# A change to a kernel

A Trainium2 kernel in raw Bass. Each change is traced through the code before it is run; then its result is given, and at the end why.

## The inputs

From the reference program:

~~~python
D_MODEL = 1024
BATCH = 1
SEQ = 256
DEPTH = 1
GRID_W = 64
CTX_LEN = 256
NORM_EPS = 1e-6
N_MOD = 6
NA_HEADS = 16
NA_HEAD_DIM = 64
NA_WIDTH = NA_HEADS * NA_HEAD_DIM
NA_KH = 8
NA_KW = 16
ROPE_BASE = 10000.0
SSD_WIDTH = 2 * D_MODEL
SSD_HEAD_DIM = 64
SSD_HEADS = SSD_WIDTH // SSD_HEAD_DIM
SSD_GROUPS = 4
SSD_STATE = 128
SSD_CONV = 5
SSD_CHUNK = 128
SSD_XBC = SSD_WIDTH + 2 * SSD_GROUPS * SSD_STATE
N_EXPERTS = 16
EXPERT_FF = 2048
EC_CAPACITY_FACTOR = 2
IN_COLS = 3 * NA_WIDTH + SSD_WIDTH + SSD_XBC + 2 * SSD_HEADS + 2 * D_MODEL
DEPTH_2 = 2
HEAD_DIM = 64
A_HEADS = 4
A_VDIM = 2 * HEAD_DIM
B_HEADS = 8
B_BRANCHES = ((128, 1), (512, 4), (2048, 16))
B_BLOCK = 128
C_HEADS = 16
C_Q_RANK = 384
C_KV_RANK = 256
C_NOPE = 64
C_ROPE = 32
C_VDIM = 64
C_SCALE = (C_NOPE + C_ROPE) ** -0.5
IDX_HEADS = 8
IDX_DIM = 64
IDX_ROPE = 32
TOPK_MAX = 256
Q_BLOCK = 128
D_FF = 4 * D_MODEL
PLE_DIM = 256
ROPE_THETA = 10000.0
EPS = 1e-6
N_EVEN = (DEPTH_2 + 1) // 2
F32 = jnp.float32
def setup_inputs(seed=0):
    out = dict(first_inputs(seed))
    for name, value in second_inputs(seed + 1).items():
        if name != "x":
            out[name + "_2"] = value
    return out
def setup_inputs(seed=0):
    import zlib
    import numpy as np
    out = dict(_drawn_inputs(seed))
    spreads = {}
    factors = {'norm_post_ffn': 3.268,
     'na_rpb': 7.136,
     'ssd_d_skip': 4.442,
     'g_cq_2': 2.743,
     'g_ckv_2': 5.435}
    for name, (base, spread) in spreads.items():
        noise = np.random.default_rng([zlib.crc32(name.encode()), seed]).standard_normal(out[name].shape)
        drawn = base * np.exp(spread * noise) if base else spread * noise
        out[name] = jnp.asarray(drawn.astype(out[name].dtype))
    for name, factor in factors.items():
        out[name] = (out[name] * factor).astype(out[name].dtype)
    return out
~~~

## The kernel

This version passes the check below. Parts that the changes do not touch are left out, as marked.

~~~python
from contextlib import ExitStack
import numpy as np
import concourse.bass as bass
from concourse import mybir
F32 = mybir.dt.float32
F32R = mybir.dt.float32r
ALU = mybir.AluOpType
ACT = mybir.ActivationFunctionType
AX = mybir.AxisListType
P = 128
L = 256
TT = L // P
D = 1024
KT = D // P
EPS = 1e-6
NEG = -1e30
HD = 64
# ... lines 18 to 21 left out
SSD_W, SSD_HEADS, SSD_G, SSD_N, CONV = 2048, 32, 4, 128, 5
GB = SSD_W // SSD_G // P
GH = SSD_HEADS // SSD_G
NE, FF, CAP = 16, 2048, 32
A_HEADS, B_HEADS = 4, 8
C_HEADS, CQ, CKV, CROPE, CNOPE = 16, 384, 256, 32, 64
# ... lines 28 to 31 left out
SKIP0 = 4 * SSD_HEADS + 4 * HD
BIASES = 5
ADA_FIRST, ADA_SET = 4, 4
LAM_INIT = 0.2
# ... lines 36 to 47 left out
def constants():
# ... lines 49 to 76 left out
    turned = np.concatenate([cr[0][:32], cr[1][:32]])
# ... lines 78 to 97 left out
def layouts(v):
# ... lines 99 to 110 left out
    pc = [col(a["b_ada"][0])] + [col(a["norm_" + n][0]) for n in ("pre_mix", "post_mix", "pre_ffn", "post_ffn")]
# ... lines 112 to 127 left out
    bias = np.where(ok[None], a["na_rpb"][0][:, dr, dc], f(NEG)).astype(f)
# ... lines 129 to 132 left out
    for n, c0, c1, kt, width in (("qk", 0, 2 * D, KT, 256), ("v", 2 * D, z0, 4, 512), ("z", z0, x0, KT, 256), ("x", x0, bc0, KT, 256),
                                 ("bc", bc0, dt0, KT, SSD_N), ("dt", dt0, dt0 + 2 * SSD_HEADS, KT, 2 * SSD_HEADS),
                                 ("g", dt0 + 2 * SSD_HEADS, w.shape[1], KT, 256)):
# ... lines 136 to 143 left out
    for n, kt, width in (("mlp_in", KT, 256), ("mlp_out", 4, 512), ("ple_proj", 2, D)):
# ... lines 145 to 163 left out
def build(nc, d, out):
    es = ExitStack()
    with es:
# ... lines 167 to 179 left out
        late = sb("late", [P, 4 * D])
# ... lines 181 to 188 left out
        heads = sb("heads", [P, SKIP0 + SSD_HEADS])
# ... lines 190 to 195 left out
        lam = sb("lam", [P, 8])
        sT = sb("sT", [P, KT, 32 + 2 * (ADA_SET - 1)])
        small = sb("small", [P, 64])
        epsc = sb("epsc", [P, 1])
        bank = [es.enter_context(nc.psum_tensor(f"bank{i}", [P, 512], F32)) for i in range(8)]
# ... lines 201 to 206 left out
        def pc(name, i, n=1):
            return pcol[:, PCOL[name] + i:PCOL[name] + i + n]
        ident, ones = cm("ident"), cm("ones")
# ... lines 210 to 229 left out
        gemm_ready, gemm_freed = sem("gemm_ready"), sem("gemm_freed")
# ... lines 231 to 240 left out
        raw_ready, swap_ready, swap_freed, rope_done = (sem(n) for n in (
            "raw_ready", "swap_ready", "swap_freed", "rope_done"))
        bias_in = [sem(f"bias_in{i}") for i in range(BIASES)]
        att_scores, att_biased, att_exp, att_probs, att_turned, att_copied, att_out, att_stored = (sem(n) for n in (
            "att_scores", "att_biased", "att_exp", "att_probs", "att_turned", "att_copied", "att_out", "att_stored"))
        counts = {}
        def stepper(eng, s):
            def link(ins):
                counts[id(s)] = counts.get(id(s), 0) + 1
                ins.then_inc(s, 1)
                eng.wait_ge(s, counts[id(s)])
# ... lines 252 to 262 left out
        GROUP, groups = {}, 0
# ... lines 264 to 272 left out
        SPLIT = []
# ... lines 274 to 325 left out
        FIRST_EXPERT, EXPERT_KEPT = len(chunks), 8
# ... lines 327 to 372 left out
        def split_upper(act, name):
            c = CHUNK[name]
            act.wait_ge(slot_full[c % SLOTS], slot_count(c))
            act.copy(halves_of(name, ring_parts)[1], halves_of(name, ring)[0]).then_inc(hi_made, 1)
        def split_lower(dve, name):
            lo, hi = halves_of(name, ring_parts)
            dve.wait_ge(hi_made, SPLIT.index(name) + 1)
            dve.tensor_tensor(lo, halves_of(name, ring)[0], hi, ALU.subtract).then_inc(lo_made, 1)
        PIECE = 512
        def split_lower_pool(pool, name):
# ... lines 383 to 386 left out
            for c in range(0, kt * n, PIECE):
                ins = pool.tensor_tensor(lo[:, c:c + PIECE], whole[:, c:c + PIECE], hi[:, c:c + PIECE], ALU.subtract)
            ins.then_inc(lo_made, 1)
# ... lines 390 to 398 left out
        def product3(pe, out, a, b, start, stop):
            pe.matmul(out, a[0], b[0], start=start, stop=False)
            pe.matmul(out, a[0], b[1], start=False, stop=False)
            return pe.matmul(out, a[1], b[0], start=False, stop=stop)
# ... lines 403 to 407 left out
        def feat_groups(pe, name, blocks, rows, t0, t1, first, n_groups, ready=None):
            for i in range(n_groups):
                n, block = first + i, blocks + i
                w = split_chunk(pe, name if name in CHUNK else f"{name}_{block // 2}")
                c = block % 2 * P
                if n >= 4:
                    pe.wait_ge(gemm_freed, n - 3)
                for k in range(KT):
                    if ready is not None and i == 0:
                        ready(pe, k)
# ... lines 418 to 423 stand in the diff
                for i in range(tiles):
                    n = first + i
# ... lines 426 to 432 stand in the diff
                if u == 0:
                    last.then_inc(chunk_used, 1)
        def feat_groups_whole(pe, name, blocks, act, t0, t1, first, n_groups):
            w = slot(name)
            wait_chunk(pe, name)
            kt = chunks[CHUNK[name]][1]
            for i in range(n_groups):
# ... lines 440 to 446 left out
        def token_groups_whole(pe, name, act, tiles, width, first):
# ... lines 448 to 450 left out
            for i in tiles:
# ... lines 452 to 454 left out
                for k in range(kt):
                    last = pe.matmul(bank[n % 4][:, 0:width], act[:, k, i * P:(i + 1) * P], w[:, k, 0:width],
                                     start=k == 0, stop=k == kt - 1)
                last.then_inc(gemm_ready, 1)
        def rows_product(pe, name, rows, before_last):
            for t in range(TT):
                for h in range(2):
# ... lines 462 to 466 left out
                    for k in range(KT):
                        last = pe.matmul(bank[4 + 2 * t + h][:, :], rows[:, k, t * P:(t + 1) * P], w[:, k, :], start=k == 0, stop=k == KT - 1)
                    last.then_inc(rows_ready, 1)
        def rows_product3(pe, name, rows, before_last, made):
# ... lines 471 to 489 left out
        hn_hi, hn_lo = (hn_parts[:, i, 0:KT, :] for i in range(2))
        def root_of_rows(act, halves, junk, c, done, squared=None, first=0):
# ... lines 492 to 502 left out
            act.activation(small[:, c + 3:c + 4], small[:, c + 1:c + 2], ACT.Sqrt, bias=small[:, c + 2:c + 3], scale=1.0 / D).then_inc(done, 1)
# ... lines 504 to 538 left out
        def turned_tile(dve, end, t, mul=None, parts=False, lower=None):
            link = stepper(dve, dve_step)
            lower = hn_lo if lower is None else lower
            for j in range(2):
# ... lines 543 to 545 left out
                if mul is None and parts:
                    hi, lo = (x[:, 4 * j:4 * j + 4, t * P:(t + 1) * P] for x in (hn_hi, gate_lo))
                    link(dve.tensor_copy(hi, src))
                    dve.tensor_tensor(lo, src, hi, ALU.subtract).then_inc(hn_made, 1)
# ... lines 550 to 558 left out
                for k in range(4):
                    i = 4 * j + k
                    ins = dve.scalar_tensor_tensor(lower[:, i, t * P:(t + 1) * P], src[:, k, :], mul[:, i:i + 1],
                                                   hn_hi[:, i, t * P:(t + 1) * P], ALU.mult, ALU.subtract)
                ins.then_inc(hn_made, 1)
# ... lines 564 to 584 left out
        def residual(dve, end, tmp, t):
# ... lines 586 to 590 left out
            for h in range(2):
                x = x_halves[t][h]
                dve.scalar_tensor_tensor(x, tmp[:, 2 * t + h, :], small[:, c:c + 1], x, ALU.mult, ALU.add).then_inc(x_done, 1)
# ... lines 594 to 632 left out
        def first_root(act, i):
            act.wait_ge(sq_done, 2 * i + 2)
            act.activation(small[:, 8 + 2 * i:10 + 2 * i], small[:, 2 * i:2 * i + 2], ACT.Sqrt, bias=epsc[:, :], scale=1.0 / D).then_inc(std_done, 1)
# ... lines 636 to 647 left out
        def upper_rows(act, i, k):
            act.activation(hT_hi[:, k, i * L:(i + 1) * L], (xT, cT)[i][:, k, :], ACT.Identity,
                           bias=(mod, modc)[i][:, k:k + 1], scale=mul1[:, i, k:k + 1]).then_inc(upper_made, 1)
# ... lines 651 to 658 left out
        def ada_act(act):
# ... lines 660 to 664 left out
            for t in range(TT):
                act.activation(xn_x[:, t, :], x_early[:, t, :], ACT.Square, accum_out=small[:, t:t + 1]).then_inc(sq_done, 1)
# ... lines 667 to 669 left out
            act.copy(hi[:, 0:1024], whole[:, 0:1024]).then_inc(first_halves, 1)
            act.copy(hi[:, 1024:2048], whole[:, 1024:2048]).then_inc(hi_made, 1)
# ... lines 672 to 677 left out
        def ctx_square(act, t):
            act.wait_ge(ctx_in, 16)
            act.activation(xn_c[:, t, :], ctx[:, t, :], ACT.Square, accum_out=small[:, 2 + t:3 + t]).then_inc(sq_done, 1)
        def take_ctx(act, g):
            act.wait_ge(tr_ready, 4 + g + 1)
            act.copy(cT[:, 2 * g:2 * g + 2, :], bank[6 + g % 2][:, :].rearrange("p (k l) -> p k l", k=2)).then_inc(ctx_taken, 1)
# ... lines 684 to 688 left out
        def ada_pool(pool):
# ... lines 690 to 692 left out
            for c in range(1024, 2048, PIECE):
                ins = pool.tensor_tensor(lo[:, c:c + PIECE], whole[:, c:c + PIECE], hi[:, c:c + PIECE], ALU.subtract)
            ins.then_inc(first_halves, 1)
# ... lines 696 to 729 left out
        def ada_dve(dve):
            link = stepper(dve, dve_step)
            dve.memset(epsc[:, :], EPS).then_inc(eps_pads_ready, 1)
# ... lines 733 to 745 left out
            dve.tensor_tensor(lo[:, 0:1024], halves_of("q0_0", ring)[0][:, 0:1024], hi[:, 0:1024], ALU.subtract).then_inc(lo_made, 1)
# ... lines 747 to 750 left out
            dve.scalar_tensor_tensor(mul1[:, 0, :], mod[:, 8:16], 1.0, pc("pre_mix", 0, 8), ALU.add, ALU.mult).then_inc(mul1_ready, 1)
# ... lines 752 to 759 left out
            dve.scalar_tensor_tensor(mul1[:, 1, :], modc[:, 8:16], 1.0, pc("pre_mix", 0, 8), ALU.add, ALU.mult).then_inc(mul1_ready, 1)
# ... lines 761 to 791 left out
        def grow_out(copy, eng, i):
            for h in range(2):
                eng.wait_ge(grow_ready, 2 * i + h + 1)
                copy(grow[:, 512 * h:512 * h + 512], bank[4 + h][:, :]).then_inc(grow_in, 1)
        rope_n = {"act": 0, "pe": 0, "dve": 0}
# ... lines 797 to 806 left out
        def rope_act(act, group, extra=None):
# ... lines 808 to 810 left out
            if n >= 2:
                act.wait_ge(rope_done, n - 1)
# ... lines 813 to 816 left out
            act.copy(raw[:, n % 2, :], gemm_bank(group)[:, 0:L]).then_inc(gemm_freed, 1)
# ... lines 818 to 824 left out
        def roped_groups(pe, name, rows, t1, swap, between, ready=None, extra={}):
            n = GROUP[name]
            for b in range(4):
                feat_groups(pe, name, b, rows, 0, t1, n + b, 1, ready if b == 0 else None)
# ... lines 829 to 832 left out
            between()
            rope_pe(pe, n + 3, swap)
        def rope_dve(dve, cos, sin, outs):
            link = stepper(dve, dve_step)
            n = rope_n["dve"]
            rope_n["dve"] += 1
            dve.wait_ge(swap_ready, n + 1)
            if n:
                dve.wait_ge(rope_done, n)
# ... lines 842 to 844 left out
            for i, (dst, p0, p1) in enumerate(outs):
                ins = dve.tensor_tensor(dst, rp[p0:p1, 0, :], rp[p0:p1, 1, :], ALU.add)
                if i < len(outs) - 1:
                    link(ins)
            ins.then_inc(rope_done, 1)
        AHEAD, TURN = 3, 4
        SCORES = (0, 1, 2, 7)
        SOFT = 4
        stat = sb("stat", [P, 3, SOFT])
        LEAST, TOTAL, SHARE = range(3)
        counted = {"sets": 0, "units": 0, "values": 0}
        class Attention:
            def __init__(self, units, parts, width, bias, scale, s, pr, turned, turned_banks, score_banks=SCORES):
                self.score_banks = score_banks
                self.units, self.parts, self.width, self.bias = units, parts, width, bias
                self.scale, self.s, self.pr, self.turned, self.turned_banks = scale, s, pr, turned, turned_banks
                self.sets, self.first = counted["sets"], counted["units"]
                counted["sets"] += units * parts
                counted["units"] += units
            def turned_bank(self, u):
                return bank[self.turned_banks[u % len(self.turned_banks)]]
            def score_bank(self, i):
# ... lines 867 to 897 stand in the diff
                A.before_bias(dve, i)
                u, w = i // A.parts, A.width(i // A.parts)
# ... lines 900 to 911 stand in the diff
                elif i % 2 == 0:
# ... lines 913 to 956 stand in the diff
            blk, qt, side = unit(u)
            return 2 * blk + side
        def head_values(A, v, PT, heads, causal, first, store, banks=(4, 5)):
            def value(pe, u):
                blk, qt, side = unit(u)
                if qt == 0 or side == 0:
                    return
                pe.wait_ge(att_copied, A.first + u + 1)
                if blk >= len(banks):
                    pe.wait_ge(att_stored, first // 2 + blk - len(banks) + 1)
                n = A.width(u) // P
                for k in range(n):
                    q0 = P if causal and k == 1 else 0
                    for s in range(2):
                        h = 2 * blk + s
                        last = pe.matmul(bank[banks[blk % len(banks)]][64 * s:64 * s + 64, q0:L], v[:, k, HD * h:HD * h + HD], PT[:, h % 3, k, q0:L],
                                         start=k == 0, stop=k == n - 1)
                last.then_inc(att_out, 1)
            def after(dve, u):
                blk, qt, side = unit(u)
                if qt == 0 or side == 0:
                    return
                dve.wait_ge(att_out, first // 2 + blk + 1)
                dve.tensor_copy(store(blk), bank[banks[blk % len(banks)]][:, 0:L]).then_inc(att_stored, 1)
            def turned_free(act, u):
                h = head_of(u)
                if h >= 3:
                    act.wait_ge(att_out, first // 2 + (h - 3) // 2 + 1)
            counted["values"] += heads
            return value, after, turned_free
# ... lines 987 to 993 left out
        s_na, pr_na, PT_na = r2.take(AHEAD, 512), r2.take(AHEAD, 512), r2.take(3, 4, L)
# ... lines 995 to 1017 left out
        def first_queries(pe):
            x = [t[:, :, 0:L] for t in hT]
            def add(w, b, k, i, first=False, last=False):
                return pe.matmul(bank[b][:, 0:L], w[:, k, b % 2 * P:b % 2 * P + P], x[i][:, k, :], start=first, stop=last,
                                 skip_group_check=True)
            def parts(name):
# ... lines 1024 to 1087 left out
        def first_half_pe(pe):
# ... lines 1089 to 1096 left out
            pe.wait_ge(rope_done, 8)
            pe.wait_ge(gemm_freed, GROUP["v0"] + 4)
        def first_half_act(act):
# ... lines 1100 to 1118 left out
            act.copy(ada_more[:, 0, :], bank[7][:, :]).then_inc(ada_copied, 1)
# ... lines 1120 to 1122 left out
        def take_values(act, hf):
            for i in range(4):
                g = GROUP[f"v{hf}"] + i
                act.wait_ge(gemm_ready, g + 1)
                act.copy(v_na[:, i, :], bank[g % 4][:, :]).then_inc(gemm_freed, 1)
# ... lines 1128 to 1260 left out
        def na_scores_of(hf):
            def scores(pe, u, b):
                blk, qt, side = unit(u)
                p = slice(64 * side, 64 * side + 64)
                return pe.matmul(b[:, :], q_halves[hf][p, blk, qt * P:(qt + 1) * P], kT_halves[hf][p, blk, :], start=True, stop=True)
# ... lines 1266 to 1295 left out
        av = free[:, 0:256].rearrange("p (t h) -> p t h", t=4)
# ... lines 1297 to 1429 left out
        def ssd_pool(pool):
            units = [n for n in SPLIT[SPLIT.index("xs1_0"):SPLIT.index("gates_7") + 1] if not n.startswith("z")]
# ... lines 1432 to 1467 left out
        def ssd_pe(pe):
# ... lines 1469 to 1479 left out
            def scores(g):
                pe.wait_ge(conv_silu, XB * g + XB)
                pe.wait_ge(xt_done, 5 * g + 4)
                for s in range(TT):
                    last = pe.matmul(bank[7][:, s * L:(s + 1) * L], conv[:, 4, 0, s * P:(s + 1) * P], convC, start=True, stop=True)
                last.then_inc(cb_ready, 1)
# ... lines 1486 to 1705 left out
        def ssd_dve(dve):
# ... lines 1707 to 1740 left out
            def weight(g, i):
# ... lines 1742 to 1750 left out
                for dr in range(2):
# ... lines 1752 to 1756 left out
                    else:
                        ins = dve.tensor_tensor(per_head(xw[:, dr, i - 2, :]), src, spread(wctx[:, i - 2, h]), ALU.mult)
                        ins.then_inc(xw_done, 1)
                if i >= 2:
                    dve.wait_ge(xw_done, 4 * g + 2 * (i - 1))
                    ins = dve.drain()
# ... lines 1763 to 1775 left out
            def add_carried(g):
                for dr in range(2):
                    for t in range(TT):
# ... lines 1779 to 1781 left out
                        ins = dve.tensor_tensor(yoff[:, t, :], yoff[:, t, :], yo2, ALU.add)
# ... lines 1783 to 1974 left out
        def route_exp(act, t):
            act.wait_ge(aff_max, t + 1)
            act.activation(aff[:, t, :], bank[t][:, 0:NE], ACT.Exp, bias=small[:, 26 + t:27 + t],
                           accum_out=small[:, 28 + t:29 + t]).then_inc(aff_exp, 1)
# ... lines 1979 to 2010 left out
        HALF = NE // 2
# ... lines 2012 to 2097 left out
        FE = FIRST_EXPERT
# ... lines 2099 to 2132 left out
        def expert_pe(pe, e, e2):
            first = type(e) is int and e == 0
            rows = xgT[:, HALF] if first else xg[:, e2]
# ... lines 2136 to 2283 left out
        def take_ple(act, l, i):
            t, h = i // 2, i % 2
            act.wait_ge(pp_ready, 4 * l + i + 1)
            act.copy(ppl[:, t, 512 * h:512 * h + 512], ple_bank(i)[:, :]).then_inc(pp_taken, 1)
# ... lines 2288 to 2328 left out
        def mlp_act(act, l):
            units = units_of(l)
            split_upper(act, units[SPLIT_EARLY])
            def round_hid(m):
                act.wait_ge(hid_squared, 2 * UPS * l + m + 1)
                act.copy(hid_hi[:, m, :], hid_s[:, m % HID_BUFS, :]).then_inc(hid_rounded, 1)
            for i in range(UPS):
                for m in (2 * i, 2 * i + 1):
# ... lines 2337 to 2340 left out
                    act.copy(hid_s[:, m % HID_BUFS, :], bank[n % 4][:, L:2 * L]).then_inc(hid_crossed, 1)
# ... lines 2342 to 2355 left out
        def mlp_dve(dve, l):
            units = units_of(l)
            dve.wait_ge(lo_made, SPLIT.index(units[SPLIT_EARLY]))
            split_lower(dve, units[SPLIT_EARLY])
            def lower_hid(m):
                dve.wait_ge(hid_rounded, 2 * UPS * l + m + 1)
                dve.tensor_tensor(hid_lo[:, m, :], hid_s[:, m % HID_BUFS, :], hid_hi[:, m, :], ALU.subtract).then_inc(hid_made, 1)
            for i in range(UPS):
                for m in (2 * i, 2 * i + 1):
# ... lines 2365 to 2367 left out
                    dve.tensor_tensor(s, s, bank[n % 4][:, 0:L], ALU.add).then_inc(gemm_freed, 1)
# ... lines 2369 to 2440 left out
        def ple_dve(dve, l):
            link = stepper(dve, dve_step)
            for t in range(TT):
                for h in range(2):
# ... lines 2445 to 2449 left out
                    dve.tensor_tensor(x, x, gterm[:, h, :], ALU.add).then_inc(x_done, 1)
# ... lines 2451 to 2463 left out
        v_ab = {t: r6.take(TT, 512) for t in "ab"}
        s_ab, pr_ab = r6.take(SOFT, L), r6.take(AHEAD, L)
        PT_a, PT_b = r6.take(2, TT, P), r6.take(3, TT, L)
        first_map = r6.take(L)
        oA, oA2 = r6.take(8, P), r6.take(8, P)
        obT = r6.take(KT, L)
        sub = r6.take(4, 8)
        lam_sub_sum, lam_sub_root, av_ready, av_stored, sub_done, sub_ready, sub_out = (sem(n) for n in (
            "lam_sub_sum", "lam_sub_root", "av_ready", "av_stored", "sub_done", "sub_ready", "sub_out"))
        causal_w = lambda qt: P * (qt + 1)
        def mask_of(m, qt):
            return masks[:, m, 0:P] if qt == 0 else masks[:, m, P:3 * P]
# ... lines 2476 to 2511 stand in the diff
                    if b % 2:
                        ab_split(split_lower, dve, f"{t}q_{b // 2}")
                for b in range(4):
                    rope_dve(dve, tb("ab_kc"), tb("ab_ks"), [(k_ab[t][:, b, :], 0, 128)])
                    if b % 2:
# ... lines 2517 to 2529 stand in the diff
                h, qt = u // 2, u % 2
                p = slice(64 * m, 64 * m + 64)
                return pe.matmul(b[:, 0:causal_w(qt)], q_ab["a"][p, h, qt * P:(qt + 1) * P], k_ab["a"][p, h, 0:causal_w(qt)],
                                 start=True, stop=True)
            def value_a(pe, u):
                h, qt = u // 2, u % 2
                pe.wait_ge(att_copied, AA.first + u + 1)
                if u >= 2:
                    pe.wait_ge(av_stored, u - 1)
                for k in range(qt + 1):
# ... lines 2540 to 2564 stand in the diff
            ple_products(pe, 0, ATTENTION)
        AB.values_first = counted["values"] - 8
        def ab_att_act(act):
# ... lines 2568 to 2577 stand in the diff
            link = stepper(dve, dve_step)
            dve.wait_ge(tab_in, 32)
# ... lines 2580 to 2599 stand in the diff
        tmp_o = ro.take(4, 512)
        r9 = Region(AFTER_N)
        cct = r9.take(TT, CW)
        krep = r9.take(TT, P)
        kirep = r9.take(TT, P)
        rot = r9.take(2, TT, 64)
        kiT = r9.take(L)
        assert r9.at >= AFTER_N + KT * L
# ... lines 2608 to 2620 left out
        s_c, pr_c, PT_c = r9.take(SOFT, L), r9.take(AHEAD, L), r9.take(3, TT, L)
# ... lines 2622 to 2626 left out
        AC = Attention(2 * C_HEADS, 1, lambda u: causal_w(unit(u)[1]), lambda u: bsel[:, unit(u)[1], 0:causal_w(unit(u)[1])], C_SCALE, lambda i: s_c[:, i % SOFT, :], pr_c,
                       lambda u: PT_c[:, head_of(u) % 3, 0:unit(u)[1] + 1, unit(u)[1] * P:unit(u)[1] * P + P], (3, 6), (1, 2, 7, 0))
        AC.together = 1
        AC.values_first = counted["values"]
        AC.hooks = head_values(AC, v_c, PT_c, C_HEADS, True, counted["values"], lambda blk: oTc[:, blk, :])
# ... lines 2632 to 2639 left out
        def c_pe(pe):
            rows = hn_hi, cin_lo
# ... lines 2642 to 2719 left out
            def scores(pe, u, b):
                h, qt = head_of(u), unit(u)[1]
                if qt == 0:
                    pe.wait_ge(q_rotated, h + 1)
                if u < 4:
                    pe.wait_ge(gemm_freed, GROUP["uq"] + C_HEADS - (3, 2, 2, 0)[u])
                return pe.matmul(b[:, 0:causal_w(qt)], q_c[:, h, qt * P:(qt + 1) * P], k_c[:, h, 0:causal_w(qt)], start=True, stop=True)
# ... lines 2727 to 2730 left out
        def c_act(act):
            link = stepper(act, act_step)
            junk = acc.rearrange("p t l -> p (t l)")
            def latent_root(t, j):
# ... lines 2735 to 2737 left out
                act.activation(stc[:, 4 + 2 * j + t:5 + 2 * j + t], stc[:, 2 * j + t:2 * j + t + 1], ACT.Sqrt, bias=epsc[:, :],
                               scale=1.0 / n).then_inc(c_std, 1)
            def round_latent(i):
                act.wait_ge(ct_ready, i + 1)
                gain = pc("cq", i) if i < 3 else pc("ckv", i - 3)
                act.activation(latT_hi[:, i, :], latent_bank(i)[:, 0:L], ACT.Copy, scale=gain).then_inc(lat_rounded, 1)
            for i, (c, t) in enumerate(((1, 0), (0, 0), (0, 1), (1, 1))):
# ... lines 2745 to 2747 left out
                act.copy(cct[:, t, 512 * c:512 * c + w], bank[n % 4][:, 0:w]).then_inc(gemm_freed, 1)
# ... lines 2749 to 2763 left out
            for n in range(2 * IDX_HEADS):
# ... lines 2765 to 2771 left out
                if n % 2:
# ... lines 2773 to 2776 left out
                    act.copy(k_c[64:128, 2 * b + 1, :], bank[g % 4][64:128, 0:L]).then_inc(gemm_freed, 1)
            split_upper(act, "uq_1")
            for i in range(4):
# ... lines 2780 to 2782 left out
                act.copy(v_c[:, t, 512 * h:512 * h + 512], bank[n % 4][:, :]).then_inc(gemm_freed, 1)
            split_upper(act, "uq_2")
            for h in range(C_HEADS):
# ... lines 2786 to 2789 left out
                act.copy(q_c[:, h, :], bank[n % 4][:, 0:L]).then_inc(gemm_freed, 1)
# ... lines 2791 to 2801 left out
        def c_dve(dve):
            link = stepper(dve, dve_step)
            def turned_block(i):
                b = latent_bank(i)
                dve.wait_ge(ct_ready, i + 1)
                if i < 5:
                    gain = pc("cq", i) if i < 3 else pc("ckv", i - 3)
                    dve.wait_ge(lat_rounded, ROUNDED_ROWS + i + 1)
                    ins = dve.scalar_tensor_tensor(latT_lo[:, i, :], b[:, 0:L], gain, latT_hi[:, i, :], ALU.mult, ALU.subtract)
                elif i == 6:
                    for odd in range(2):
                        p = slice(64 - 64 * odd, 128 - 64 * odd)
                        ins = dve.tensor_copy(k_c[p, odd:C_HEADS:2, :], b[p, 0:L].unsqueeze(1).broadcast_to([64, C_HEADS // 2, L]))
                        if not odd:
                            link(ins)
                else:
                    ins = dve.tensor_copy(kiT, b[:, 0:L])
# ... lines 2819 to 2888 left out
        def _(sp):
# ... lines 2890 to 2945 left out
            after = FE + EXPERT_KEPT * NE
# ... lines 2947 to 3065 left out
~~~

## The check

Each version is built for the chip and then run in the instruction-level simulator with its race detector on. The run must end, and the outputs must be finite and agree with the reference within bounds. A version can fail by a data race, a semaphore race, a deadlock, NaN or inf, wrong values, a read of memory that it has not written, or a refusal by the build. The simulator fills memory that was never written with NaN and refuses most reads of bytes that still belong to an earlier tile. The race detector takes semaphore waits and drains, with what follows from them, as order. Queue order serves between TensorE's matmuls and transposes, except in the row-tile case below; on another engine it does not order a compute instruction's write after an earlier compute instruction's read, whatever the distance. It also counts as data races, when nothing orders them, two engines on one PSUM bank and 32-partition quadrant, reads included; two matmuls from different row tiles of one tiling mode into one bank and quadrant; and two Pool instructions in which different Q7 cores both read or both write the same 16 partitions, the cores being counted from each operand's start partition. A wait on an engine's compute instruction covers its earlier compute instructions. Most reads of SBUF or PSUM bytes last written under another tensor's name are refused, padding included.

## Change 1, to the kernel above

~~~diff
--- before.py
+++ after.py
@@ -418,6 +418,9 @@
                     last = product3(pe, bank[n % 4][:, 0:t1 - t0], [x[:, k, c:c + P] for x in w], [x[:, k, t0:t1] for x in rows],
                                     k == 0, k == KT - 1)
                 last.then_inc(gemm_ready, 1)
+        def value_bank(n):
+            i = n - GROUP["bv"]
+            return bank[(3, 6)[i]] if i in (0, 1) else bank[n % 4]
         def token_groups(pe, name, rows, tiles, first):
             for u in range(2):
                 w = split_chunk(pe, f"{name}_{u}")
@@ -426,7 +429,7 @@
                     if u == 0 and n >= 4:
                         pe.wait_ge(gemm_freed, n - 3)
                     for k in range(4):
-                        last = product3(pe, bank[n % 4][:, :], [x[:, 4 * u + k, i * P:(i + 1) * P] for x in rows], [x[:, k, :] for x in w],
+                        last = product3(pe, value_bank(n)[:, :], [x[:, 4 * u + k, i * P:(i + 1) * P] for x in rows], [x[:, k, :] for x in w],
                                         u == 0 and k == 0, u == 1 and k == 3)
                     if u == 1:
                         last.then_inc(gemm_ready, 1)
@@ -867,31 +870,49 @@
                 return bank[self.score_banks[i % len(self.score_banks)]]
             before_bias = staticmethod(lambda dve, i: None)
             together = 2
+            follows = None
+            def pr_slot(self, u):
+                return (u + (self.follows.units if self.follows else 0)) % AHEAD
+            def pe_steps(self):
+                return self.units * self.parts + TURN + 2
+            def act_steps(self):
+                return self.units * self.parts + TURN
+            def dve_steps(self):
+                return self.units * self.parts + TURN + 5
+        def att_pe_step(pe, A, scores, value, between, step):
+            n = A.units * A.parts
+            if step in between:
+                between[step](pe)
+            if step < n and step % A.together == 0:
+                biased = step + A.together - len(A.score_banks)
+                if biased > 0 or A.follows:
+                    pe.wait_ge(att_biased, A.sets + biased)
+                for i in range(A.together):
+                    scores(pe, step + i, A.score_bank(step + i)).then_inc(att_scores, 1)
+            i = step - TURN - 2
+            if 0 <= i < n and i % A.parts == A.parts - 1:
+                value(pe, i // A.parts)
+            i = step - TURN
+            if 0 <= i < n and i % A.parts == A.parts - 1:
+                u = i // A.parts
+                pe.wait_ge(att_probs, A.first + u + 1)
+                back = len(A.turned_banks)
+                if u >= back or A.follows:
+                    pe.wait_ge(att_copied, A.first + u - back + 1)
+                for k in range(A.width(u) // P):
+                    last = pe.transpose(A.turned_bank(u)[:, k * P:(k + 1) * P], A.pr[:, A.pr_slot(u), k * P:(k + 1) * P], ident)
+                last.then_inc(att_turned, 1)
         def att_pe(pe, A, scores, value, between={}):
-            n = A.units * A.parts
-            for step in range(n + TURN + 2):
-                if step in between:
-                    between[step](pe)
-                if step < n and step % A.together == 0:
-                    biased = step + A.together - len(A.score_banks)
-                    if biased > 0:
-                        pe.wait_ge(att_biased, A.sets + biased)
-                    for i in range(A.together):
-                        scores(pe, step + i, A.score_bank(step + i)).then_inc(att_scores, 1)
-                i = step - TURN - 2
-                if 0 <= i < n and i % A.parts == A.parts - 1:
-                    value(pe, i // A.parts)
-                i = step - TURN
-                if 0 <= i < n and i % A.parts == A.parts - 1:
-                    u = i // A.parts
-                    pe.wait_ge(att_probs, A.first + u + 1)
-                    back = len(A.turned_banks)
-                    if u >= back:
-                        pe.wait_ge(att_copied, A.first + u - back + 1)
-                    for k in range(A.width(u) // P):
-                        last = pe.transpose(A.turned_bank(u)[:, k * P:(k + 1) * P], A.pr[:, u % AHEAD, k * P:(k + 1) * P], ident)
-                    last.then_inc(att_turned, 1)
-        def att_dve(dve, A, after, lam_of=None, between={}):
+            for step in range(A.pe_steps()):
+                att_pe_step(pe, A, scores, value, between, step)
+        def two_pe(pe, first, second):
+            late = first[0].units * first[0].parts
+            for step in range(late + second[0].pe_steps()):
+                if step >= late:
+                    att_pe_step(pe, *second, step - late)
+                if step < first[0].pe_steps():
+                    att_pe_step(pe, *first, step)
+        def att_dve_step(dve, A, after, lam_of, between, step):
             link = stepper(dve, dve_step)
             n = A.units * A.parts
             def bias(i):
@@ -900,12 +921,14 @@
                 dve.wait_ge(att_scores, A.sets + i + 1)
                 if i >= SOFT:
                     dve.wait_ge(att_probs, A.first + (i - SOFT) // A.parts + 1)
+                elif A.follows:
+                    dve.wait_ge(att_probs, A.first + (i - SOFT) // A.follows.parts + 1)
                 dve.tensor_tensor_reduce(out=A.s(i)[:, 0:w], in0=A.score_bank(i)[:, 0:w], in1=A.bias(u), scale=-A.scale, scalar=3e38,
                                          op0=ALU.add, op1=ALU.min, accum_out=stat[:, LEAST, i % SOFT:i % SOFT + 1]).then_inc(att_biased, 1)
             def probs(i):
                 u, w = i // A.parts, A.width(i // A.parts)
-                e, pr, share = A.s(i)[:, 0:w], A.pr[:, u % AHEAD, 0:w], stat[:, SHARE, i % SOFT:i % SOFT + 1]
-                if i % A.parts == A.parts - 1 and u >= AHEAD:
+                e, pr, share = A.s(i)[:, 0:w], A.pr[:, A.pr_slot(u), 0:w], stat[:, SHARE, i % SOFT:i % SOFT + 1]
+                if i % A.parts == A.parts - 1 and (u >= AHEAD or A.follows):
                     dve.wait_ge(att_turned, A.first + u - AHEAD + 1)
                 if A.parts == 1:
                     dve.tensor_scalar(pr, e, share, None, ALU.mult).then_inc(att_probs, 1)
@@ -913,44 +936,62 @@
                     link(dve.tensor_scalar(lam_of[1][:, 0:w], e, share, None, ALU.mult))
                 else:
                     dve.scalar_tensor_tensor(pr, e, share, lam_of[1][:, 0:w], ALU.mult, ALU.add).then_inc(att_probs, 1)
-            for step in range(0, n + TURN + 5, 2):
-                for i in (step, step + 1):
-                    if i in between:
-                        between[i](dve)
-                    if i < n:
-                        bias(i)
-                i = step - 2
-                if 0 <= i < n:
-                    pair = slice(i % SOFT, i % SOFT + 2)
-                    dve.wait_ge(att_exp, A.sets + i + 2)
-                    link(dve.reciprocal(stat[:, SHARE, pair], stat[:, TOTAL, pair]))
-                    if A.parts == 2:
-                        second = stat[:, SHARE, i % SOFT + 1:i % SOFT + 2]
-                        link(dve.tensor_tensor(second, second, lam_of[0], ALU.mult))
-                    probs(i)
-                    probs(i + 1)
-                for i in (step - TURN - 4, step - TURN - 3):
-                    if 0 <= i < n and i % A.parts == A.parts - 1:
-                        after(dve, i // A.parts)
+            for i in (step, step + 1):
+                if i in between:
+                    between[i](dve)
+                if i < n:
+                    bias(i)
+            i = step - 2
+            if 0 <= i < n:
+                pair = slice(i % SOFT, i % SOFT + 2)
+                dve.wait_ge(att_exp, A.sets + i + 2)
+                link(dve.reciprocal(stat[:, SHARE, pair], stat[:, TOTAL, pair]))
+                if A.parts == 2:
+                    second = stat[:, SHARE, i % SOFT + 1:i % SOFT + 2]
+                    link(dve.tensor_tensor(second, second, lam_of[0], ALU.mult))
+                probs(i)
+                probs(i + 1)
+            for i in (step - TURN - 4, step - TURN - 3):
+                if 0 <= i < n and i % A.parts == A.parts - 1:
+                    after(dve, i // A.parts)
+        def att_dve(dve, A, after, lam_of=None, between={}):
+            for step in range(0, A.dve_steps(), 2):
+                att_dve_step(dve, A, after, lam_of, between, step)
+        def two_dve(dve, first, second):
+            late = first[0].units * first[0].parts
+            for step in range(0, late + second[0].dve_steps(), 2):
+                if step >= late:
+                    att_dve_step(dve, *second, step - late)
+                if step < first[0].dve_steps():
+                    att_dve_step(dve, *first, step)
+        def att_act_step(act, A, turned_free, between, step):
+            n = A.units * A.parts
+            if step in between:
+                between[step](act)
+            i = step
+            if i < n:
+                u, w = i // A.parts, A.width(i // A.parts)
+                j = i % SOFT
+                act.wait_ge(att_biased, A.sets + i + 1)
+                s = A.s(i)[:, 0:w]
+                act.activation(s, s, ACT.Exp, bias=stat[:, LEAST, j:j + 1], scale=-1.0, accum_out=stat[:, TOTAL, j:j + 1]).then_inc(att_exp, 1)
+            i = step - TURN
+            if 0 <= i < n and i % A.parts == A.parts - 1:
+                u = i // A.parts
+                act.wait_ge(att_turned, A.first + u + 1)
+                turned_free(act, u)
+                k = A.width(u) // P
+                act.copy(A.turned(u), A.turned_bank(u)[:, 0:k * P].rearrange("p (k q) -> p k q", q=P)).then_inc(att_copied, 1)
         def att_act(act, A, turned_free, between={}):
-            n = A.units * A.parts
-            for step in range(n + TURN):
-                if step in between:
-                    between[step](act)
-                i = step
-                if i < n:
-                    u, w = i // A.parts, A.width(i // A.parts)
-                    j = i % SOFT
-                    act.wait_ge(att_biased, A.sets + i + 1)
-                    s = A.s(i)[:, 0:w]
-                    act.activation(s, s, ACT.Exp, bias=stat[:, LEAST, j:j + 1], scale=-1.0, accum_out=stat[:, TOTAL, j:j + 1]).then_inc(att_exp, 1)
-                i = step - TURN
-                if 0 <= i < n and i % A.parts == A.parts - 1:
-                    u = i // A.parts
-                    act.wait_ge(att_turned, A.first + u + 1)
-                    turned_free(act, u)
-                    k = A.width(u) // P
-                    act.copy(A.turned(u), A.turned_bank(u)[:, 0:k * P].rearrange("p (k q) -> p k q", q=P)).then_inc(att_copied, 1)
+            for step in range(A.act_steps()):
+                att_act_step(act, A, turned_free, between, step)
+        def two_act(act, first, second):
+            late = first[0].units * first[0].parts
+            for step in range(late + second[0].act_steps()):
+                if step >= late:
+                    att_act_step(act, *second, step - late)
+                if step < first[0].act_steps():
+                    att_act_step(act, *first, step)
         def unit(u):
             return u // 4, u // 2 % 2, u % 2
         def head_of(u):
@@ -2476,36 +2517,48 @@
         AA = Attention(8, 2, lambda u: causal_w(u % 2), lambda u: mask_of(0, u % 2), 1.0, lambda i: s_ab[:, i % SOFT, :], pr_ab, lambda u: PT_a[:, u % 2, 0:u % 2 + 1, :], (3, 6))
         AB = Attention(16, 1, lambda u: causal_w(unit(u)[1]), lambda u: mask_of(1, unit(u)[1]), 1.0, lambda i: s_ab[:, i % SOFT, :], pr_ab,
                        lambda u: PT_b[:, head_of(u) % 3, 0:unit(u)[1] + 1, unit(u)[1] * P:unit(u)[1] * P + P], (3, 6))
+        AB.follows = AA
         AB.hooks = head_values(AB, v_ab["b"], PT_b, 8, True, counted["values"], lambda blk: obT[:, 4 + blk, :])
         def ab_proj_pe(pe):
             for t in "ab":
                 for m in "qk":
                     roped_groups(pe, t + m, (hn_hi, hn_lo), L, "swap32", lambda: None, halves_turned(EXPERTS) if t + m == "aq" else None)
-                token_groups(pe, t + "v", (hn_hi, hn_lo), TT, GROUP[t + "v"])
+                if t == "a":
+                    token_groups(pe, "av", (hn_hi, hn_lo), TT, GROUP["av"])
+        def take_rows(act, t):
+            for i in range(TT):
+                n = GROUP[t + "v"] + i
+                act.wait_ge(gemm_ready, n + 1)
+                act.copy(v_ab[t][:, i, :], value_bank(n)[:, :]).then_inc(gemm_freed, 1)
         def ab_split(split, eng, name):
             if CHUNK[name] + 3 <= CHUNK["bv_1"]:
                 split_after(split, eng, name)
         def ab_proj_act(act):
             split_upper(act, "ak_0")
+            act.wait_ge(lam_sub_sum, 2)
+            act.activation(lam[:, 2:4], lam[:, 0:2], ACT.Exp).then_inc(lam_sub_root, 1)
             for t in "ab":
                 for m in "qk":
                     for b in range(4):
                         rope_act(act, GROUP[t + m] + b)
                         if b % 2:
                             ab_split(split_upper, act, f"{t}{m}_{b // 2}")
-                for i in range(TT):
-                    n = GROUP[t + "v"] + i
-                    act.wait_ge(gemm_ready, n + 1)
-                    act.copy(v_ab[t][:, i, :], bank[n % 4][:, :]).then_inc(gemm_freed, 1)
+                if t == "a":
+                    take_rows(act, t)
                 for u in range(2):
                     ab_split(split_upper, act, f"{t}v_{u}")
-            act.wait_ge(lam_sub_sum, 2)
-            act.activation(lam[:, 2:4], lam[:, 0:2], ACT.Exp).then_inc(lam_sub_root, 1)
         def ab_proj_dve(dve):
             link = stepper(dve, dve_step)
+            hv = heads[:, 128:SKIP0].rearrange("p (i d) -> p i d", i=4)
+            for i in range(2):
+                dve.tensor_tensor_reduce(out=oA[:, i, 0:HD], in0=hv[:, 2 * i, :], in1=hv[:, 2 * i + 1, :], scale=1.0, scalar=0.0,
+                                         op0=ALU.mult, op1=ALU.add, accum_out=lam[:, i:i + 1]).then_inc(lam_sub_sum, 1)
             dve.wait_ge(lo_made, SPLIT.index("ak_0"))
             split_lower(dve, "ak_0")
             dve.wait_ge(tab_in, 32)
+            dve.wait_ge(lam_sub_root, 1)
+            link(dve.tensor_tensor(lam[:, 4:5], lam[:, 2:3], lam[:, 3:4], ALU.subtract))
+            link(dve.tensor_scalar(lam[:, 5:6], lam[:, 4:5], -1.0, -LAM_INIT, ALU.mult, ALU.add))
             for t in "ab":
                 for b in range(4):
                     rope_dve(dve, tb("ab_qc"), tb("ab_qs"), [(q_ab[t][:, b, :], 0, 128)])
@@ -2517,13 +2570,6 @@
                         ab_split(split_lower, dve, f"{t}k_{b // 2}")
                 for u in range(2):
                     ab_split(split_lower, dve, f"{t}v_{u}")
-            hv = heads[:, 128:SKIP0].rearrange("p (i d) -> p i d", i=4)
-            for i in range(2):
-                dve.tensor_tensor_reduce(out=oA[:, i, 0:HD], in0=hv[:, 2 * i, :], in1=hv[:, 2 * i + 1, :], scale=1.0, scalar=0.0,
-                                         op0=ALU.mult, op1=ALU.add, accum_out=lam[:, i:i + 1]).then_inc(lam_sub_sum, 1)
-            dve.wait_ge(lam_sub_root, 1)
-            link(dve.tensor_tensor(lam[:, 4:5], lam[:, 2:3], lam[:, 3:4], ALU.subtract))
-            link(dve.tensor_scalar(lam[:, 5:6], lam[:, 4:5], -1.0, -LAM_INIT, ALU.mult, ALU.add))
         def ab_att_pe(pe):
             def scores_a(pe, i, b):
                 u, m = i // 2, i % 2
@@ -2540,25 +2586,30 @@
                     last = pe.matmul(bank[4 + u % 2][:, 0:P], PT_a[:, u % 2, k, :], v_ab["a"][:, k, h * P:(h + 1) * P],
                                      start=k == 0, stop=k == qt)
                 last.then_inc(av_ready, 1)
-            pe.wait_ge(gemm_freed, GROUP["bv"] + TT)
-            pe.wait_ge(rope_done, rope_n["dve"])
-            att_pe(pe, AA, scores_a, value_a)
-            def turn_a(pe, r):
+            pe.wait_ge(gemm_freed, GROUP["bv"])
+            pe.wait_ge(rope_done, rope_n["pe"] - 8)
+            def values_of_b(pe):
+                token_groups(pe, "bv", (hn_hi, hn_lo), TT, GROUP["bv"])
+                pe.wait_ge(gemm_freed, GROUP["bv"] + TT)
+            def turn_a(pe):
+                pe.wait_ge(att_biased, AB.sets + 16)
                 pe.wait_ge(sub_done, 1)
-                if r:
-                    pe.wait_ge(sub_out, 2)
-                for i in range(4):
-                    last = pe.transpose(bank[5][:, i * P:(i + 1) * P], oA[:, 4 * r + i, :], ident)
-                last.then_inc(sub_ready, 1)
-            def sub_taken(pe):
-                pe.wait_ge(sub_out, 4)
-            pe.wait_ge(av_stored, 8)
+                for i in range(8):
+                    last = pe.transpose(bank[i // 4][:, i % 4 * P:(i % 4 + 1) * P], oA[:, i, :], ident)
+                    if i % 4 == 3:
+                        last.then_inc(sub_ready, 1)
             def scores_b(pe, u, b):
                 blk, qt, side = unit(u)
                 p = slice(64 * side, 64 * side + 64)
+                if u == 0:
+                    pe.wait_ge(rope_done, rope_n["pe"])
                 return pe.matmul(b[:, 0:causal_w(qt)], q_ab["b"][p, blk, qt * P:(qt + 1) * P], k_ab["b"][p, blk, 0:causal_w(qt)],
                                  start=True, stop=True)
-            att_pe(pe, AB, scores_b, AB.hooks[0], {6: lambda pe: turn_a(pe, 0), 9: lambda pe: turn_a(pe, 1), 13: sub_taken})
+            def value_b(pe, u):
+                if u == 3:
+                    pe.wait_ge(av_stored, 8)
+                AB.hooks[0](pe, u)
+            two_pe(pe, (AA, scores_a, value_a, {4: values_of_b}), (AB, scores_b, value_b, {20: turn_a}))
             pe.wait_ge(sub_out, 4)
             pe.wait_ge(att_stored, (AB.values_first + 8) // 2)
             rows_product(pe, "o0", obT, lambda pe: turn_tile(pe, ATTENTION, 0))
@@ -2568,10 +2619,10 @@
             def free_a(act, u):
                 if u >= 2:
                     act.wait_ge(av_ready, u - 1)
-            att_act(act, AA, free_a)
-            act.wait_ge(lam_sub_sum, 3)
-            act.activation(sub[:, 1, :], sub[:, 0, :], ACT.Sqrt, bias=epsc[:, :], scale=1.0 / P).then_inc(lam_sub_root, 1)
-            att_act(act, AB, AB.hooks[2])
+            def root_a(act):
+                act.wait_ge(lam_sub_sum, 3)
+                act.activation(sub[:, 1, :], sub[:, 0, :], ACT.Sqrt, bias=epsc[:, :], scale=1.0 / P).then_inc(lam_sub_root, 1)
+            two_act(act, (AA, free_a, {4: lambda act: take_rows(act, "b")}), (AB, AB.hooks[2], {16: root_a}))
             split_upper(act, units_of(0)[0])
             close_attention_act(act, 0, ATTENTION, rows_ready, [ROWS["o0"] + j + 1 for j in range(4)], tmp_o)
         def ab_att_dve(dve):
@@ -2580,20 +2631,22 @@
             def after_a(dve, u):
                 dve.wait_ge(av_ready, u + 1)
                 dve.tensor_copy(oA[:, u, :], bank[4 + u % 2][:, 0:P]).then_inc(av_stored, 1)
-            att_dve(dve, AA, after_a, lam_of=(lam[:, 5:6], first_map))
-            dve.wait_ge(av_stored, 8)
-            link(dve.tensor_tensor(oA2, oA, oA, ALU.mult))
-            dve.tensor_reduce(sub[:, 0, :], oA2, AX.X, ALU.add).then_inc(lam_sub_sum, 1)
+                dve.wait_ge(av_stored, u + 1)
+                ins = dve.tensor_tensor_reduce(out=oA2[:, u, :], in0=oA[:, u, :], in1=oA[:, u, :], scale=1.0, scalar=0.0,
+                                               op0=ALU.mult, op1=ALU.add, accum_out=sub[:, 0, u:u + 1])
+                if u == 7:
+                    ins.then_inc(lam_sub_sum, 1)
             def scale_a(dve):
                 dve.wait_ge(lam_sub_root, 2)
                 link(dve.reciprocal(sub[:, 2, :], sub[:, 1, :]))
                 link(dve.tensor_scalar(sub[:, 3, :], sub[:, 2, :], 1.0 - LAM_INIT, None, ALU.mult))
                 dve.tensor_tensor(oA, oA, sub[:, 3, :].unsqueeze(2).broadcast_to([P, 8, P]), ALU.mult).then_inc(sub_done, 1)
-            def take_a(dve, r):
-                dve.wait_ge(sub_ready, r + 1)
-                for i in range(2):
-                    dve.tensor_scalar(obT[:, 2 * r + i, :], bank[5][:, i * L:i * L + L], pc("sub", 0), None, ALU.mult).then_inc(sub_out, 1)
-            att_dve(dve, AB, AB.hooks[1], between={3: scale_a, 8: lambda dve: take_a(dve, 0), 11: lambda dve: take_a(dve, 1)})
+            def take_a(dve):
+                for r in range(2):
+                    dve.wait_ge(sub_ready, r + 1)
+                    for i in range(2):
+                        dve.tensor_scalar(obT[:, 2 * r + i, :], bank[r][:, i * L:i * L + L], pc("sub", 0), None, ALU.mult).then_inc(sub_out, 1)
+            two_dve(dve, (AA, after_a, (lam[:, 5:6], first_map), {}), (AB, AB.hooks[1], None, {18: scale_a, 22: take_a}))
             dve.wait_ge(grow_loaded, 16)
             close_dve(dve, ATTENTION, tmp_o, pc("mlp_pre2", 0, 8), parts=True)
         ro = Region(r6.at)
~~~

### Trace

1. The hunks, in order.
 - `value_bank`: bv groups go to banks 3 and 6; `token_groups` writes there.
 - Attention loops become step functions. `AB.follows = AA`, `pr_slot`, and extra waits on `att_biased`, `att_probs`, `att_turned`, `att_copied`. `two_pe`, `two_act`, `two_dve` start AB at AA step 16.
 - Projection: bv leaves `ab_proj_pe`; `take_rows`; the lambda block (`oA`, `lam`, `lam_sub_sum`, `lam_sub_root`) moves to the front.
 - `ab_att_pe`: weaker entry waits, `values_of_b` at step 4, one `turn_a` in banks 0 and 1, `value_b` waiting on `av_stored`.
 - ACT: `root_a` at AB step 16. DVE: squares per unit into `oA2`, `scale_a` at 18, `take_a` at 22.

2. Lambda block. DVE writes `oA[:, 0:2, 0:HD]` and `lam[:, 0:2]`, `lam_sub_sum` = 2. ACT does `split_upper(act, "ak_0")`, then the Exp. DVE does `split_lower`, which needs only that earlier `hi_made`, then waits `lam_sub_root, 1`. No cycle. Could the early `oA` write hit rows that PE still reads? In the earlier order DVE also wrote `oA` with no wait on the bv product, so `oA` cannot overlap the hn rows in code that passes. What the region held before the projection is in left-out lines. The later write `oA[:, 0, :]` in `after_a` is ordered after the first by the `lam_sub_root` wait.

3. Entry waits. Removed: `gemm_freed` at bv+2 and all of `rope_done`. New: `gemm_freed >= GROUP["bv"]` covers the ACT reads of every q/k group and the copies of av. `rope_done >= rope_n["pe"] - 8` leaves out the four q and four k ropes of b, so q and k of a are done. The counter for "pe" is advanced in a left-out line.

4. Is a rope swap bank still being read when scores go out? Scores 0 to 3 write banks 0, 1, 2, 7 and bv writes 3, 6 with no wait that covers b's last ropes. The swap bank is left out. Banks 0 to 3 are the gemm banks; banks 4 and 5 are first written by `value_a` at steps 7 and 9. That comes after `pe.wait_ge(gemm_freed, GROUP["bv"] + TT)`: ACT frees those groups at its step 4, after Exp 3, after bias 3, which follows every rope on DVE. A wait on an engine's compute instruction covers its earlier compute instructions, so swap banks 4 and 5 would be safe; 6 or 7 would not. The printed lines do not decide it.

5. bv at step 4. PE has issued scores 0 to 3, needing nothing further. ACT reaches step 4 after Exp 0 to 3; DVE steps 0 and 2 give those biases. DVE bias 4 waits for scores 4, which follow bv on PE; bv needs only ACT's `take_rows` and chunks split in the projection. No cycle. The first transposition (u=0, step 5, bank 3) follows the full wait. Only bv's two group numbers take the `(3, 6)` branch; writer and reader both call `value_bank`.

6. Score hand-over. AB i=0 at PE step 16: `biased` = -2, so the wait is AA.sets+14, covering 12 and 13 in banks 0 and 1. At AB step 2, AA.sets+16 covers banks 2 and 7. Scores of different units in one bank are separated by these waits.

7. The `s_ab` slots. AB i=0,1: (i-4)//2 = -2, wait AA.first+7, unit 6 (sets 12, 13): the right owners. i=2,3: AA.first+8, unit 7. DVE at step 18 issues that after AA's own step 16 did `probs(14)` and `probs(15)`, so it does not wait for itself. `stat` LEAST was read by Exp 12 to 15, waited for through `att_exp`; SHARE readers are covered by those `att_probs` waits.

8. `pr` slots. AB u=0 has (0+8)%3 = 2, last held by AA u=5; the wait is AA.first+6, which is unit 5 turned. u=1: slot 0, AA u=6, +7. u=2: slot 1, AA u=7, +8. u=3 returns to slot 2 with AB u=0 turned. Each matches.

9. Turned banks. AA u=7 is turned at PE step 19 in bank 6; AB u=0 at step 20 in bank 3 waits `att_copied` AB.first-1, unit 6, bank 3's last user. ACT copies AA u=7 at step 19 and AB u=0 at step 20. Every count rises in the order its index assumes.

10. Does the overlap stall? DVE step 18: AB `probs(0)` and `probs(1)` need turned 6 and 7, PE steps 15 and 17, both before the scores of step 18. DVE step 20: `probs(3)` needs AB u=0 turned at PE step 20, which waits for `probs(0)` of DVE step 18. PE step 21: AA value 7 needs `av_stored` 6, stored at DVE step 18, and copy 8, ACT step 19. DVE step 22 stores u=7; `dve_steps` 25 reaches it. All advance.

11. AB values: u=3, PE step 25, waits `av_stored, 8`, so banks 4 and 5 have been emptied of AA. Later `att_stored` and `att_out` waits keep their counts.

12. Tail. `after_a` waits `av_stored, u + 1` before squaring `oA[:, u, :]`; unit 7's increment brings `lam_sub_sum` to 3, covering earlier squares. `root_a` at ACT AB step 16 raises `lam_sub_root` to 2; `scale_a` at DVE 18 follows it, so its `oA` write is ordered after the squaring reads. `turn_a` at PE AB step 20 waits all sixteen AB biases and `sub_done`, then fills banks 0 and 1; `take_a` reads each bank after its own `sub_ready`. PE step 20 needs copies up to u=13, ACT 17, whose `att_out` 3 is PE step 17's value, issued before that step's transposition. `take_a` at DVE 22 precedes only store 15, whose value is PE step 21. No cycle.

13. After both, PE waits `sub_out, 4` and `att_stored`: banks 0, 1, 4, 5 are free; 2 and 7 by the bias wait, 3 and 6 by the copies the values waited for.

14. Legality: the added reductions are VectorE on SBUF; `copy` of banks 3 and 6 is ScalarE, which the Trainium skill's PSUM page lists as a PSUM reader.

15. Weighing: no printed line shows a fault. The riskiest access is the early score or bv write into banks 6 and 7 while b's last ropes finish; the unseen swap bank decides it. The closest closed risk is the `pr` and `s_ab` reuse, closed by the `A.follows` waits. The forecast is a pass.

Verdict before the run: it passes the check (chance of passing: 77 in 100).

### Result

The version passed the check. It also gave the right result on a Trainium2 chip.

## Why change 1 passed

A near version deadlocked:

~~~text
DeadlockException: Deadlock detected!
simulate(): machine quiescent with 26 timeline(s) still parked — deadlock:
  core 0 I-10431: parked on SemWait { wait: SyncWait { sync_type: semaphore, id: 151, ant_name: Some("att_turned"), wait_mode: sem_ge_imm, wait_value: Some(43), wait_reg: None }, receive_overhead_ns: 8 }
  core 0 I-13401: parked on SemWait { wait: SyncWait { sync_type: semaphore, id: 151, ant_name: Some("att_turned"), wait_mode: sem_ge_imm, wait_value: Some(43), wait_reg: None }, receive_overhead_ns: 7 }
[cut]
~~~

From that version to this one:

~~~diff
--- before.py
+++ after.py
@@ -2607,5 +2607,6 @@
                                  start=True, stop=True)
             def value_b(pe, u):
-                pe.wait_ge(av_stored, 8)
+                if u == 3:
+                    pe.wait_ge(av_stored, 8)
                 AB.hooks[0](pe, u)
             two_pe(pe, (AA, scores_a, value_a, {4: values_of_b}), (AB, scores_b, value_b, {20: turn_a}))
~~~

The riskiest line is `pe.wait_ge(av_stored, 8)` inside `value_b`, now that AA and AB interleave. The eighth `av_stored` comes from `after_a` for unit 7 on VectorE at combined step 22. There `two_dve` runs AB's part first, and `probs(5)` waits `att_turned` for AB.first + 5 - 3 + 1 = AB.first + 3, the transposition of AB unit 2. TensorE issues that in AB step 6, also combined step 22, where `att_pe_step` calls `value` (unit 0) before the transposition.

Waiting at every unit, the near version stops TensorE at unit 0. VectorE then never reaches `after_a` for unit 7, and AB unit 2 is never turned. Its message shows two instructions parked on `att_turned` 43. With AB.first at 40 (inferred: 32 earlier neighbourhood units and AA's 8), 43 is AB unit 2. The pair is likely VectorE's `probs(5)` and ScalarE's copy of that unit.

`if u == 3:` moves the wait to AB step 9, after the transposition. It still protects banks 4 and 5, because `head_values` returns early for units 0 to 2. Before the change the wait stood between two complete `att_pe` loops, and VectorE finished AA before starting AB. The deciding rule, that each engine's queue stops at an unmet wait, comes from the code's order, and the message agrees.

The trace in hindsight. The forecast was right. Step 11 came closest: it placed the `av_stored` wait at "u=3, PE step 25", which recounts correctly, and used it only to show that banks 4 and 5 were emptied. Step 10 tested the overlap but stopped short of VectorE step 22's `probs(5)`, which needs unit 2 turned at TensorE step 22, so the place where the near version stuck was not walked. Step 4 left the swap bank open and step 2 left open what the region of `oA` held earlier; both rested on left-out lines, and the passing run settles them for the checker only.

To carry over. When two software-pipelined loops are interleaved, take each wait that one loop has on the other's last results and check, within that combined step, whether the producing engine first needs something the waiting engine issues after the wait.
